# A change to a kernel

A Trainium2 kernel in raw Bass. Each change is traced through the code before it is run; then its result is given, and at the end why.

## The inputs

From the reference program:

~~~python
D_MODEL = 1024
BATCH = 1
SEQ = 256
DEPTH = 1
RET_HEADS = 8
RET_HEAD_DIM = 64
RET_WIDTH = RET_HEADS * RET_HEAD_DIM
RET_CHUNK = 128
MLA_HEADS = 8
MLA_NOPE_DIM = 64
MLA_ROPE_DIM = 32
MLA_V_DIM = 64
MLA_Q_RANK = 256
MLA_KV_RANK = 128
MLA_WIDTH = MLA_HEADS * MLA_V_DIM
MIX_WIDTH = RET_WIDTH + MLA_WIDTH
IN_WIDTH = 4 * RET_WIDTH + MLA_Q_RANK + MLA_KV_RANK + MLA_ROPE_DIM
D_FF = 2816
CONV_WIDTH = 3
Q_BLOCK = 128
ROPE_BASE = 10000.0
EPS = 1e-6
DEPTH_2 = 2
GRID_W = 64
CTX_LEN = 256
LN_EPS = 1e-5
HEAD_DIM = 64
N_HEADS_A = D_MODEL // (2 * HEAD_DIM)
V_DIM = 2 * HEAD_DIM
QK_W = N_HEADS_A * 2 * HEAD_DIM
V_W = N_HEADS_A * V_DIM
ATTN_OUT = V_W
ATTN_SCALE = HEAD_DIM ** -0.5
ROPE_AXIS_PAIRS = HEAD_DIM // 4
CHUNK = 128
SGU_GROUPS = 4
SGU_W = D_MODEL // 2
SGU_GC = SGU_W // SGU_GROUPS
AB_IN = 2 * QK_W + V_W + 2 * SGU_W
AB_OUT = ATTN_OUT + SGU_W
AB_SPLITS = [QK_W, 2 * QK_W, 2 * QK_W + V_W, 2 * QK_W + V_W + SGU_W]
POOL_WINDOWS = (2, 4, 8, 16)
P_HEADS = 8
def setup_inputs(seed=0):
    out = dict(first_inputs(seed))
    for name, value in second_inputs(seed + 1).items():
        if name != "x":
            out[name + "_2"] = value
    return out
def setup_inputs(seed=0):
    import zlib
    import numpy as np
    out = dict(_drawn_inputs(seed))
    spreads = {}
    factors = {'ret_gn_w': 21.324,
     'mla_q_norm_w': 8.0,
     'mla_kv_norm_w': 7.782,
     'ffn_norm_w': 3.328,
     'conv_b': 14.672,
     'ada_b_2': 2.952,
     'diff_lam_2': 5.43,
     'diff_norm_g_2': 21.4,
     'sgu_ln_g_2': 23.136,
     'sgu_ln_b_2': 47.829,
     'sgu_b_2': 7.76,
     'pool_scale_2': 4.804}
    for name, (base, spread) in spreads.items():
        noise = np.random.default_rng([zlib.crc32(name.encode()), seed]).standard_normal(out[name].shape)
        drawn = base * np.exp(spread * noise) if base else spread * noise
        out[name] = __import__('jax').numpy.asarray(drawn.astype(out[name].dtype))
    for name, factor in factors.items():
        out[name] = (out[name] * factor).astype(out[name].dtype)
    return out
~~~

## The kernel

This version passes the check below. Parts that the changes do not touch are left out, as marked.

~~~python
import math
import numpy as np
import concourse.bass as bass
from concourse import mybir
F32 = mybir.dt.float32
F32R = mybir.dt.float32r
F16 = mybir.dt.float16
U32 = mybir.dt.uint32
I32 = mybir.dt.int32
ALU = mybir.AluOpType
ACT = mybir.ActivationFunctionType
AX = mybir.AxisListType.X
SLOTS = 5
ASLOTS = 4
# ... lines 15 to 28 left out
    at = 0
# ... lines 30 to 37 left out
T_PEER = (141, 431)
T_PIN, T_PG, T_PO, T_END = 413, 421, 423, 703
STAGE = ([(T_IN, "in"), (T_UQ, "lat"), (T_UKV + 1, "in"), (T_WO, "wo"), (T_UP, "up"), (T_DN, "dn"), (T_AB, "ab"), (T_ABO, "abo"),
          (T_PEER[0], "peer0"), (T_PIN, "pool"), (T_PEER[1], "peer1")])
# ... lines 42 to 47 left out
def heads(step, *lags):
    return tuple(step - lag if 0 <= step - lag < 8 else None for lag in lags)
# ... lines 50 to 60 left out
class Line:
    def __init__(self, sem):
        self.sem, self.n, self.when, self.strict = sem, 0, {}, False
    def mark(self, *events, by=1):
        self.n += by
        for e in events:
            self.when[e] = self.n
        return self.sem, by
    def at(self, event):
        return self.sem, self.when[event] if self.strict else self.when.get(event, 1)
    def now(self):
        return self.sem, max(self.n, 1)
class Tally:
    def _nothing(self, *a, **k):
        return self
    matmul = transpose = activation = tensor_tensor = tensor_scalar = scalar_tensor_tensor = _nothing
# ... lines 77 to 83 stand in the diff
        plan.setdefault(slot, []).append((kind, i))
    places = [("in", n) for n in (5, 7, 13, 14, 19, 20, 21)] + [("wo", 4)]
# ... lines 86 to 93 stand in the diff
            put("step1", s, "up", slot[1] + 2)
# ... lines 95 to 101 stand in the diff
ADA_PLAN = ada_plan()
def ada_two(i):
    return i < 2
def ada_half(i):
# ... lines 106 to 112 stand in the diff
SETS = ((0, 64), (64, 32))
ROWS = sum(n for _, n in SETS)
# ... lines 115 to 121 stand in the diff
def moves():
    out = []
    for t, n in SETS:
# ... lines 125 to 130 left out
def native(n):
    return any(T + 16 <= n < T + 272 for T in T_PEER)
def bc(ap, shape):
    return ap.to_broadcast(shape)
class Plan:
    def __init__(self, nc, A, out):
# ... lines 137 to 143 left out
        self.ring = tiles(f("ring", [128, SLOTS * 1024 + 32]))
# ... lines 145 to 163 left out
        self.aring = a("aring", 2048, [128, ASLOTS, 1024])
        self.acc = a("acc", 6144, [128, 2, 1024])
        self.abr = a("abr", 8192, [128, 2, 1024])
# ... lines 167 to 192 left out
        self.row = a("row", 21504, [128, 1024])
# ... lines 194 to 226 left out
        self.gring = a("gring", 26624, [128, GSLOTS, 1024])
# ... lines 228 to 242 left out
        self.ggr = a("ggr", 35136, [128, 128])
        self.dots = a("dots", 35264, [128, 96])
# ... lines 245 to 253 stand in the diff
        self.vbr = a("vbr", 7168, [128, 2, 1024])
        self.pp = a("pp", 7168, [128, 2, 1024])
# ... lines 256 to 259 left out
        for key, at in (("abo", 30720), ("peer0", 2048), ("pool", 29696), ("peer1", 2048)):
            self.ln[key] = [a(f"{n}_{key}", at + i * 1024, [128, w]) for i, (n, w) in
                            enumerate((("gb", 1024), ("lg", 1024), ("lb", 1024), ("yy", 2048)))]
        self.gsc = nc.dram_tensor("gsc", (4, 1024), F32, kind="Internal").ap()
        self.xsc = nc.dram_tensor("xsc", (2, 128, 2048), F32, kind="Internal").ap()
# ... lines 265 to 267 left out
        self.sc_ = s(16)
# ... lines 269 to 278 left out
        self.ld = [self.line(f"ring{i}_loaded") for i in range(SLOTS)]
        self.ald = [self.line(f"ada{i}_loaded") for i in range(ASLOTS)]
        self.abl = [self.line(f"adab{i}_loaded") for i in range(2)]
        self.hi = self.line("split_hi")
        self.gathered = [self.line(f"rows{i}_gathered") for i in range(GSLOTS)]
        self.lo_dve = self.line("split_lo_dve")
# ... lines 285 to 290 stand in the diff
        self.begin()
    def fixed(self, name, shape, dt=F32):
# ... lines 293 to 303 left out
    def line(self, name):
        if name not in self.lines:
            self.lines[name] = Line(self.nc.alloc_semaphore(f"s_{name}"))
        return self.lines[name]
    def stage(self, name):
        return self.line(f"{name}_pe"), self.line(f"{name}_act"), self.line(f"{name}_dve")
# ... lines 310 to 316 left out
    def ada(self, i):
        if i < ADA_FRONT:
            return self.aring, self.acc, self.abr, self.row
# ... lines 320 to 325 stand in the diff
        return self.line([s for t, s in STAGE if t <= n][-1] + "_pe").at(("used", n))
    def tile(self, n):
# ... lines 328 to 375 left out
def pe_fold(q, P, slot):
    for kind, i in ADA_PLAN.get(slot, []):
        if kind != "fold":
# ... lines 379 to 385 stand in the diff
        if i == 0:
# ... lines 387 to 392 stand in the diff
            q.wait_ge(*P.stage("up")[2].at(("conv", 21)))
        if ADA_TASK[i][1] in (2, 5):
            for n in range(2):
                q.matmul(banks[n][:, :], P.ones[:, :], acc[:, ada_half(i), n * 512:(n + 1) * 512], start=True,
                         stop=True).then_inc(*P.ada_pe.mark(("gate", i, n), ("fold", i)))
        else:
            for z in range(2 if ada_two(i) else 1):
                for m in range(8):
                    o = FOLD_AT[i] + 8 * z + m
                    t = q.matmul(banks[0][:, o:o + 128],
                                 acc[:, z if ada_two(i) else ada_half(i), m * 128:(m + 1) * 128],
                                 P.ones[:, :], start=True, stop=True)
                t.then_inc(*P.ada_pe.mark(("cols", i, z), ("fold", i)))
def fold_out(P, i):
    return (P.ada_act if ADA_TASK[i][1] in (2, 5) else P.ada_dve).at(("fold", i))
# ... lines 408 to 410 left out
def pe_in(q, P):
    pe, act, dve = P.stage("in")
    q.wait_ge(*P.set_pool.at("ones"))
    q.wait_ge(*P.set_pool.at("ident"))
    pe_warm(q, P, 7, 20)
    pe_first(q, P)
    for i, c in enumerate(IN_CHUNK):
        w = 416 if c == 4 else 512
        for p in range(4):
# ... lines 420 to 449 left out
            for s in MLA_STEPS.get((i, p), ()):
                pe_mla_step(q, P, s)
            for s in RET_STEPS.get((i, p), ()):
# ... lines 453 to 465 left out
        for tb in range(2):
# ... lines 467 to 472 left out
    for tb in range(2):
# ... lines 474 to 493 left out
        for tb in range(2):
# ... lines 495 to 565 left out
        for tb in range(2):
# ... lines 567 to 608 left out
def pe_turns(q, P, pe, banks, src, first, slot=None):
    for tb in range(2):
# ... lines 611 to 623 left out
    (1, p, (tb,)) for tb in range(2) for p in range(1, 4)]
# ... lines 625 to 656 left out
def pe_up(q, P):
# ... lines 658 to 662 left out
    for f in range(22):
        b = P.ps[f % 4]
        for part in range(2):
            n = T_UP + 2 * f + part
            sl = pe_take(q, P, n)
            if part == 0:
                if f >= 4:
                    q.wait_ge(*dve.at(("conv", f - 4)))
                elif f < 2:
                    q.wait_ge(*(fold_out(P, 0) if f else wdve.at(("x1", 0, 0))))
# ... lines 673 to 687 left out
        for tb in halves:
# ... lines 689 to 759 left out
        h, tb = n // 2, n % 2
# ... lines 761 to 821 left out
    for tb in range(2):
# ... lines 823 to 844 left out
    for tb in range(2):
# ... lines 846 to 879 left out
        elif k in (4, 6):
            q.wait_ge(*dve.at(("mTf", (k - 4) // 2)))
        for tb in range(2):
# ... lines 883 to 936 left out
def act_gates(q, P, slot):
    for kind, i in ADA_PLAN.get(slot, []):
# ... lines 939 to 942 left out
        row = P.ada(i)[3][0:1, :]
# ... lines 944 to 952 left out
def act_row(q, P, name, dst, r, w=1024):
# ... lines 954 to 1033 left out
    for tb in range(2):
# ... lines 1035 to 1047 left out
def act_latents(q, P):
# ... lines 1049 to 1053 left out
        for tb in range(2):
# ... lines 1055 to 1058 left out
    for k in range(3):
        q.wait_ge(*pe.at(("cT", k // 2)))
        q.activation(P.cT[:, 0, k, :], P.ps[4 + k // 2][:, k % 2 * 256:k % 2 * 256 + 256], ACT.Copy,
                     scale=P.wcol("qn", k) if k < 2 else P.wcol("kvn")).then_inc(*act.mark(("cT", k)))
# ... lines 1063 to 1065 left out
def act_up_latents(q, P):
# ... lines 1067 to 1069 left out
    for i, (lo, hi) in enumerate(((0, 480), (480, 768))):
        for tb in range(2):
            q.wait_ge(*pe.at(("mq", i, tb)))
            q.activation(P.mq[:, tb, lo // 96:hi // 96, :].rearrange("p h d -> p (h d)"),
                         P.ps[4 + 2 * i + tb][:, 0:hi - lo], ACT.Copy, scale=P.rs2[:, tb:tb + 1]).then_inc(
# ... lines 1075 to 1077 left out
    for c in range(2):
        for tb in range(2):
            q.wait_ge(*pe.at(("mk", c, tb)))
            v = P.ps[4 + 2 * c + tb][:, :].rearrange("p (h d) -> p h d", d=128)
            q.activation(P.mk[:, tb, 4 * c:4 * c + 4, 0:64], v[:, :, 0:64], ACT.Copy,
                         scale=P.rs3[:, tb:tb + 1]).then_inc(*act.mark(("mk", c, tb)))
            q.activation(P.mv[:, tb, c * 256:(c + 1) * 256].rearrange("p (h d) -> p h d", d=64), v[:, :, 64:128],
                         ACT.Copy, scale=P.rs3[:, tb:tb + 1]).then_inc(*act.mark(("mv", c, tb)))
def act_mla_turned(q, P, name, dst):
    pe, act, dve = P.stage("mla")
    for g in range(4):
        q.wait_ge(*pe.at((name, g)))
        q.activation(dst[0:96, 2 * g:2 * g + 2, :].rearrange("p k t -> p (k t)"), P.ps[4 + g][0:96, :],
                     ACT.Copy).then_inc(*act.mark((name, g)))
def act_mla_turned_back(q, P, s):
    pe, act, dve = P.stage("mla")
    nt = heads(s, 2)[0]
    if nt is not None:
# ... lines 1096 to 1098 left out
        q.activation(P.sT[:, nt % 2, :], P.ps[nt % 2 if nt < 6 else 4 + nt % 2][:, 0:384], ACT.Copy).then_inc(
# ... lines 1100 to 1111 left out
def act_wo(q, P):
# ... lines 1113 to 1115 left out
    def turned(g):
        q.wait_ge(*pe.at(("turn", g)))
        for k in (2 * g, 2 * g + 1):
            p = P.ps[(2, 3, 6, 7)[g]][:, k % 2 * 256:k % 2 * 256 + 256]
            if k < 4:
                q.activation(P.hT[:, 0, k, :], p, ACT.Copy, scale=P.wcol("gn", k)).then_inc(*act.mark(("hi", k)))
            else:
                q.activation(P.mxm[:, 0, k - 4, :], p, ACT.Copy).then_inc(*act.mark(("hi", k)))
# ... lines 1124 to 1148 left out
    for tb in range(2):
# ... lines 1150 to 1152 left out
        q.activation(half(P.hn, tb, 0), half(P.xr, tb, 0), ACT.Copy, scale=P.rs4[:, tb:tb + 1]).then_inc(
# ... lines 1154 to 1171 left out
def act_up(q, P):
    wdve = P.stage("wo")[2]
    pe, act, dve = P.stage("up")
    for k in range(8):
        if k % 2 == 0:
            q.wait_ge(*pe.at(("turn", k // 2)))
        q.activation(P.hT[:, 0, k, :], P.ps[(2, 3, 6, 7)[k // 2]][:, k % 2 * 256:k % 2 * 256 + 256], ACT.Copy,
                     scale=P.wcol("ffn", k)).then_inc(*act.mark(("hi", k)))
    act_consts_ab(q, P)
    act_hi(q, P, T_UP + 1)
    for n in range(24):
# ... lines 1183 to 1185 left out
        if f >= 1:
            q.wait_ge(*dve.at(("prod", f - 1)))
            q.activation(P.aT[:, 0, f - 1, :], P.sg[:, (f - 1) % 2, :], ACT.Copy).then_inc(*act.mark(("aT", f - 1)))
        if 0 <= f < 22:
# ... lines 1190 to 1192 left out
            for part in range(2):
                ff = f + 22 * part
                q.activation(P.cv[:, f % 2, part * 256:part * 256 + 256],
                             P.ps[f % 4][:, part * 256:part * 256 + 256], ACT.Identity,
                             scale=P.wcol("cw", 88 + ff), bias=P.wcol("cb", ff)).then_inc(
# ... lines 1198 to 1205 left out
def act_down(q, P):
    pe, act, dve = P.stage("dn")
    for k in range(20):
        act_hi(q, P, T_DN + k + 2 + (k == 19))
        act_gates(q, P, ("dn", k))
        if 4 <= k < 20 and k % 2 == 0:
            j = k // 2 - 2
            if j == 0:
                q.wait_ge(*P.line("ctx_loaded").at("ctx"))
                q.wait_ge(*P.ada_dve.at(("fold", 1)))
            x = P.cTf[:, j, :]
            q.activation(x, x, ACT.Identity, scale=P.adx[:, 1, j:j + 1], bias=P.adx[:, 0, j:j + 1]).then_inc(
                *act.mark(("cT", j)))
            q.wait_ge(*act.at(("cT", j)))
            q.activation(P.cR[:, 0, j, :], x, ACT.Copy).then_inc(*act.mark(("cR", j)))
    act_ready_sqrt(q, P, 1)
    for tb in range(2):
# ... lines 1223 to 1228 left out
        q.activation(half(P.xr, tb, 0), half(P.xr, tb, 0), ACT.Copy, scale=P.rs5[:, tb:tb + 1]).then_inc(
# ... lines 1230 to 1234 left out
def act_turned(q, pe, act, ps, tmp, scale, shift):
    for k in range(8):
        if k % 2 == 0:
            q.wait_ge(*pe.at(("turn", k // 2)))
        q.activation(tmp[:, k // 2, k % 2 * 256:k % 2 * 256 + 256], ps[k // 2][:, k % 2 * 256:k % 2 * 256 + 256],
                     ACT.Identity, scale=scale[:, k:k + 1], bias=shift[:, k:k + 1]).then_inc(*act.mark(("turn", k)))
def act_ab(q, P):
    pe, act, dve = P.stage("ab")
    dpe, dact, ddve = P.stage("da")
    def turned(i, p):
        name, hf = AB_TURN.get((i, p), ("KTc", 0))
        if name != "KTc":
            dst, b = (P.KT[:, :, 256:512], 6) if name == "KT" else (P.QT, 4)
            if name == "KT" and hf == 0:
                q.wait_ge(*P.ada_pe.at(("fold", ADA_FRONT - 1)))
            for g in (2 * hf, 2 * hf + 1):
                q.wait_ge(*dpe.at((name, g)))
                q.activation(dst[:, 2 * g:2 * g + 2, :], P.ps[b + g % 2][:, :].rearrange("p (k t) -> p k t", k=2),
                             ACT.Copy).then_inc(*dact.mark((name, g)))
    q.wait_ge(*dve.at("folds"))
# ... lines 1255 to 1306 left out
def act_diff_turned(q, P, s):
    pe, act, dve = P.stage("da")
    nt = ab_step(s)[2]
    if nt is not None:
# ... lines 1311 to 1313 left out
        q.activation(P.eT[:, nt % 2, :], P.ps[6][:, :], ACT.Copy).then_inc(*act.mark(("eT", nt)))
# ... lines 1315 to 1318 left out
        h, tb = nv // 2, nv % 2
# ... lines 1320 to 1328 left out
def act_ln(q, P, key, act, dve, first):
    yy = P.ln[key][3][:, :].rearrange("p (t n) -> p t n", t=2)
    act_ready_sqrt(q, P, ("abo", "peer0", "pool", "peer1").index(key) + 2)
    for tb in range(2):
# ... lines 1333 to 1336 left out
        q.activation(half(P.xr, tb, 1), half(yy, tb, 1), ACT.Identity, scale=v, bias=P.lnb[:, tb:tb + 1]).then_inc(
# ... lines 1338 to 1342 left out
def act_abo(q, P):
    pe, act, dve = P.stage("abo")
    def turned(*groups):
        for g in groups:
# ... lines 1347 to 1353 left out
            if g < 4:
                q.activation(x, p, ACT.Copy, scale=P.dg).then_inc(*act.mark(("turn", g)))
            else:
                q.activation(x, p, ACT.Copy).then_inc(*act.mark(("turn", g)))
# ... lines 1358 to 1372 left out
    act_ln(q, P, "abo", act, dve, T_PEER[0])
def act_peer(q, P, l):
    T = T_PEER[l]
    before = P.stage(("abo", "pool")[l])
    pe, act, dve = P.stage(f"peer{l}")
    q.wait_ge(*before[2].at(("folds", l, 1)))
# ... lines 1379 to 1386 left out
    for f in range(16):
        act_hi(q, P, T + f + 2)
        if f == 2:
            q.wait_ge(*before[2].at(("y", 1, 1)))
            for z, (t, n) in enumerate(SETS):
                q.activation(P.hdup[:, z, :, :].rearrange("p k (g t) -> p k g t", t=n),
                             bc(P.hF[:, :, t:t + n].unsqueeze(2), [128, 8, 128 // n, n]), ACT.Copy).then_inc(
                    *act.mark(("hdup", z)))
        if f == 3:
            for z in range(2):
                for c in range(2):
                    q.wait_ge(*pe.at(("hrep", z, c)))
                    q.activation(P.hrep[:, z, c * 512:(c + 1) * 512], P.ps[4 + 2 * z + c][:, :], ACT.Copy).then_inc(
                        *act.mark(("hrep", z, c)))
        if f % 2:
            b = 2 * (f // 2 % 2)
            q.wait_ge(*pe.at(("q", f // 2)))
            q.activation(P.qT[:, f - 1:f + 1, :], P.psum[:, b:b + 2, 256:512], ACT.Copy).then_inc(
                *act.mark(("q2", f // 2)))
        for tb, g0 in SC_AFTER.get(f, ()):
            q.wait_ge(*pe.at(("sc", tb, g0)))
            q.activation(P.sc[:, tb, g0:g0 + 4, :].rearrange("p g n -> p (g n)"), P.ps[4 + 2 * tb + g0 // 4 % 2][:, :],
                         ACT.Copy).then_inc(*act.mark(("sc", tb, g0)))
# ... lines 1410 to 1415 stand in the diff
                q.activation(P.ij[:, 2, :], P.ij[:, 2, :], ACT.Exp).then_inc(*act.mark(("gexp", tb)))
        if p == 50:
# ... lines 1418 to 1426 left out
    for b in (0, 2):
        q.wait_ge(*pe.at(("yT", b)))
        q.activation(P.hF[:, 2 * b:2 * b + 2, ROWS:256], P.ps[4 + b][:, 0:2 * DENSE].rearrange("p (m t) -> p m t", m=2),
                     ACT.Copy).then_inc(*act.mark(("yT", b)))
    if l == 0:
        act_ln(q, P, "peer0", act, dve, T + 272)
    else:
        act_ready_sqrt(q, P, 5)
        for tb in (1, 0):
# ... lines 1436 to 1438 left out
def act_dots(q, P, l, z):
    pe, act, dve = P.stage(f"peer{l}")
    d = P.dots[:, 32 * z:32 * z + 32]
    q.wait_ge(*dve.at(("row", 32 * z + 31)))
    q.activation(d, d, ACT.Gelu_apprx_tanh).then_inc(*act.mark(("dots", z)))
def act_u(q, P, l, p):
    pe, act, dve = P.stage(f"peer{l}")
    b = U_BANK[p % 3]
    q.wait_ge(*pe.at(("u", p)))
# ... lines 1448 to 1457 stand in the diff
        *act.mark(("gelu", p)))
def act_pool(q, P):
    vpe, vact, vdve = P.stage("peer0")
    pe, act, dve = P.stage("pool")
    tmp = P.ln["peer0"][3][:, :].rearrange("p (a n) -> p a n", a=4)
    q.wait_ge(*dve.at(("folds", 1, 0)))
    act_turned(q, pe, act, P.ps, tmp, P.adc[:, 1, 1, :], P.adc[:, 1, 0, :])
    for c in range(2):
# ... lines 1466 to 1471 left out
        for tb in range(2):
            q.wait_ge(*pe.at(("k", c, 7, tb)))
            q.activation(half(P.pp, tb, c), P.ps[4 + 2 * c + tb][:, :], ACT.Copy).then_inc(*act.mark(("pp", c, tb)))
    act_hi(q, P, T_PO)
    for g in range(4):
        q.wait_ge(*pe.at(("e", g)))
        for e in range(2):
            k = 2 * g + e
            q.activation(P.mTf[:, k, :], P.ps[2 + g % 2][:, e * 256:(e + 1) * 256], ACT.Copy,
                         scale=P.wcol("ps", k)).then_inc(*act.mark(("e", k)))
# ... lines 1482 to 1484 left out
    act_ln(q, P, "pool", act, dve, T_PEER[1])
# ... lines 1486 to 1499 left out
def dve_ada(q, P, slot):
    for kind, i in ADA_PLAN.get(slot, []):
        if kind != "fold":
            task, k = i // 8, i % 8
            ring, acc, abr, row = P.ada(task)
            q.wait_ge(*P.ald[i % ASLOTS].at(i))
            if i == 0:
                q.wait_ge(*P.stage("in")[1].at("silu"))
            if k == 0:
                q.wait_ge(*P.abl[task % 2].at(task))
# ... lines 1510 to 1516 stand in the diff
                    out=a, in0=ring[:, i % ASLOTS, :], scalar=P.sc_[:, 8 * z + k:8 * z + k + 1],
                    in1=abr[:, task % 2, :] if k == 0 else a, op0=ALU.mult, op1=ALU.add).then_inc(
                    *P.ada_dve.mark(("acc", z, i), *([] if kind == "step0" else [("acc", 1, i), ("step", i)])))
    if slot[0] not in ("v", "up", "dn", "u"):
        dve_ada_cols(q, P, slot)
def dve_ada_cols(q, P, slot):
    for kind, i in ADA_PLAN.get(slot, []):
        if kind == "fold" and ADA_TASK[i][1] not in (2, 5):
            l, qn = ADA_TASK[i]
            nz = 2 if ada_two(i) else 1
            for z in range(nz):
                q.wait_ge(*P.ada_pe.at(("cols", i, nz - 1)))
                q.tensor_scalar(P.adx[:, qn, :] if z else P.adc[:, l, {0: 0, 1: 1, 3: 2, 4: 3}[qn], :],
                                P.ps[FOLD_BANK[i][0]][:, FOLD_AT[i] + 8 * z:FOLD_AT[i] + 8 * z + 8], 1.0 if qn in (1, 4) else 0.0,
                                None, ALU.add).then_inc(
                    *P.ada_dve.mark(("cols", i, z), *([("fold", i)] if z == nz - 1 else [])))
def dve_rope(q, L, dst, x, hf, cosA, sinA, scr, event):
# ... lines 1534 to 1545 left out
    q.tensor_tensor(dst[:, :, hf:2 * hf], t3, t4, ALU.add).then_inc(*L.mark(event))
def dve_rstd(q, L, act, ss, rs, n, sums, name):
    q.wait_ge(*act.at(sums))
    q.tensor_scalar(ss, ss, 1.0 / n, EPS, ALU.mult, ALU.add).then_inc(*L.mark("ms" + name))
    q.wait_ge(*act.at("sd" + name))
    q.reciprocal(rs, ss).then_inc(*L.mark("rs" + name))
def dve_rstd2(q, L, act, ss, rs, n, tb, name):
    w = rs[:, tb:tb + 1]
    q.wait_ge(*act.at(("sq", 1, tb)))
    q.tensor_tensor(w, ss[:, tb:tb + 1], ss[:, 2 + tb:3 + tb], ALU.add).then_inc(*L.mark())
    q.wait_ge(*L.now())
    q.tensor_scalar(w, w, 1.0 / n, EPS, ALU.mult, ALU.add).then_inc(*L.mark(("ms" + name, tb)))
    q.wait_ge(*act.at(("sd" + name, tb)))
    q.reciprocal(w, w).then_inc(*L.mark(("rs" + name, tb)))
def split_lo(q, L, dst, x, scale, *event):
    if scale is None:
        q.tensor_tensor(dst[1], x, dst[0].bitcast(F32), ALU.subtract).then_inc(*L.mark(*event))
    else:
        q.scalar_tensor_tensor(out=dst[1], in0=x, scalar=scale, in1=dst[0].bitcast(F32), op0=ALU.mult,
                               op1=ALU.subtract).then_inc(*L.mark(*event))
def dve_in(q, P):
# ... lines 1567 to 1569 left out
    q.wait_ge(*P.set_pool.at("iota"))
# ... lines 1571 to 1578 left out
    for i in range(5):
        for p in range(4):
# ... lines 1581 to 1588 left out
            for s in MLA_STEPS.get((i, p), ()):
# ... lines 1590 to 1592 left out
            dve_ada(q, P, ("in", n))
            for s in RET_STEPS.get((i, p), ()):
# ... lines 1595 to 1615 left out
def dve_angles(q, P):
# ... lines 1617 to 1622 left out
    for tb in range(2):
# ... lines 1624 to 1626 left out
    q.tensor_scalar(kk, ang, 1.0 / TWO_PI, MAGIC, ALU.mult, ALU.add).then_inc(*dve.mark())
    q.wait_ge(*dve.now())
    q.tensor_scalar(kk, kk, MAGIC, None, ALU.subtract).then_inc(*dve.mark())
    for v in (C1, C2, C3):
        q.wait_ge(*dve.now())
        q.scalar_tensor_tensor(out=ang, in0=kk, scalar=-v, in1=ang, op0=ALU.mult, op1=ALU.add).then_inc(*dve.mark())
# ... lines 1633 to 1650 left out
def dve_latents(q, P):
    pe, act, dve = P.stage("lat")
    for ss, n, name in ((P.ss2, 256, "2"), (P.ss3, 128, "3")):
        q.wait_ge(*act.at(("sq" + name, 1)))
        q.tensor_scalar(ss, ss, 1.0 / n, EPS, ALU.mult, ALU.add).then_inc(*dve.mark("ms" + name))
# ... lines 1656 to 1662 left out
def dve_mla_max(q, P, s):
# ... lines 1664 to 1674 left out
    q.scalar_tensor_tensor(out=e, in0=P.ps[4 + n % 2][:, 0:384], scalar=MSC, in1=P.amask[:, :], op0=ALU.mult,
                           op1=ALU.add).then_inc(*dve.mark(("esb", n)))
# ... lines 1677 to 1687 left out
    for tb in range(2):
# ... lines 1689 to 1703 left out
def dve_ret_mean(q, P, g):
# ... lines 1705 to 1708 left out
    q.tensor_reduce(m, x, AX, ALU.add).then_inc(*dve.mark())
# ... lines 1710 to 1714 left out
def dve_ret_var(q, P, g):
# ... lines 1716 to 1718 left out
    q.tensor_reduce(w, P.ro2[:, g, :].rearrange("p (a d) -> p a d", d=64), AX, ALU.add).then_inc(*dve.mark())
    q.wait_ge(*dve.now())
    q.tensor_scalar(w, w, 1.0 / 64, EPS, ALU.mult, ALU.add).then_inc(*dve.mark(("gnb", g)))
# ... lines 1722 to 1744 left out
def dve_wo(q, P):
    pe, act, dve = P.stage("wo")
    def sums(c, tb):
        x = half(P.xr, tb, c)
        q.wait_ge(*pe.at(("k", c, 3, tb)))
        q.tensor_tensor(x, x, P.ps[(0, 4)[c] + tb][:, :], ALU.add).then_inc(*dve.mark(("x1", c, tb)))
# ... lines 1751 to 1766 left out
    for tb in range(2):
# ... lines 1768 to 1772 left out
def dve_up(q, P):
# ... lines 1774 to 1780 left out
    for n in range(24):
# ... lines 1782 to 1784 left out
        if 0 <= f < 22:
            q.wait_ge(*act.at(("ev", f)))
            for part in range(2):
# ... lines 1788 to 1790 left out
                for j in (1, 2):
                    if j == 2:
                        q.wait_ge(*dve.now())
                    q.scalar_tensor_tensor(out=o[:, j:256], in0=p[:, 0:256 - j],
                                           scalar=P.wcol("cw", (2 - j) * 44 + ff), in1=o[:, j:256], op0=ALU.mult,
                                           op1=ALU.add).then_inc(
# ... lines 1797 to 1811 left out
def dve_down(q, P):
# ... lines 1813 to 1823 left out
    for tb in range(2):
        q.wait_ge(*pe.at(("y", 21, tb)))
        for c in range(2):
            x = half(P.xr, tb, c)
            q.tensor_tensor(x, x, P.ps[DN_BANK[2 * tb + c]][:, :], ALU.add).then_inc(*dve.mark(("x2", tb, c)))
# ... lines 1829 to 1832 left out
def dve_folds(q, P, dve, *norms):
    q.wait_ge(*P.ada_dve.now())
    for l, w in norms:
# ... lines 1836 to 1840 left out
        q.tensor_tensor(sh, sh, P.cols8("lb", i), ALU.add).then_inc(*dve.mark(("folds", l, w)))
def dve_ab(q, P):
    pe, act, dve = P.stage("ab")
    dpe, dact, ddve = P.stage("da")
    q.wait_ge(*P.ada_dve.now())
    q.tensor_tensor(P.adc[:, 0, 1, :], P.adc[:, 0, 1, :], P.cols8("fn"), ALU.mult).then_inc(*dve.mark("folds"))
# ... lines 1847 to 1850 left out
    def evz(i):
        c = AB_CHUNK[i]
        if i == 0:
            q.wait_ge(*P.line("gate0_stored").at("row"))
        for tb in range(2):
# ... lines 1856 to 1869 left out
    for i, c in enumerate(AB_CHUNK):
        for p in range(4):
# ... lines 1872 to 1883 left out
            if name == "KTc":
                if hf == 0:
                    q.wait_ge(*P.ada_pe.at(("fold", ADA_FRONT - 1)))
# ... lines 1887 to 1910 left out
def dve_lam(q, P, dve):
# ... lines 1912 to 1916 left out
    q.tensor_reduce(P.lm[:, 0:1], lj[:, 256:320], AX, ALU.add).then_inc(*dve.mark())
    q.tensor_reduce(P.lm[:, 1:2], lj[:, 320:384], AX, ALU.add).then_inc(*dve.mark("lm"))
# ... lines 1919 to 1926 left out
def dve_diff_mix(q, P, s):
    act, dve = P.stage("da")[1:]
    nm = ab_step(s)[1]
    if nm is not None:
# ... lines 1931 to 1941 left out
        q.scalar_tensor_tensor(out=e0, in0=e0, scalar=z[:, 0:1], in1=e1, op0=ALU.mult, op1=ALU.add).then_inc(
# ... lines 1943 to 1947 left out
        h, tb = nv // 2, nv % 2
        q.wait_ge(*pe.at(("o", nv)))
        q.tensor_copy(P.MB[:, tb, h * 128:(h + 1) * 128], P.ps[7][:, 0:128]).then_inc(*dve.mark(("ao", nv)))
def dve_head_ms(q, P, h0):
# ... lines 1952 to 1954 left out
    q.tensor_scalar(w, x, 1.0 / 128, LN_EPS, ALU.mult, ALU.add).then_inc(*dve.mark(("hms", h0)))
# ... lines 1956 to 1961 left out
    for tb in range(2):
# ... lines 1963 to 1965 left out
def dve_gate_norm(q, P, p, act, dve):
# ... lines 1967 to 1969 left out
    for tb in ((0, 1), (0,), (1,))[p]:
        o, ag = P.GV[:, tb, :], P.gag[:, 2 * tb:2 * tb + 2]
        if p == 0:
# ... lines 1973 to 1978 left out
            q.tensor_scalar(ag[:, 1:2], ag[:, 1:2], LN_EPS, None, ALU.add).then_inc(*dve.mark(("gvar", tb)))
        else:
# ... lines 1981 to 1987 left out
            q.tensor_tensor(o, o, P.slb[:, :], ALU.add).then_inc(*dve.mark(("gv", tb)))
def dve_ln_sums(q, P, key, pe, dve, tb, *chunks):
# ... lines 1990 to 1997 left out
    for c in chunks:
        o = half(yy, tb, c)
        q.wait_ge(*dve.at(("y", tb, c)))
        q.scalar_tensor_tensor(out=o, in0=half(P.xr, tb, c), scalar=ALPHA, in1=o, op0=ALU.mult, op1=ALU.add).then_inc(
# ... lines 2002 to 2029 left out
    for tb in range(2):
# ... lines 2031 to 2058 left out
    for tb in range(2):
        dve_ln_sums(q, P, "abo", pe, dve, tb, 1)
        dve_ln_end(q, P, "abo", act, dve, tb)
def dve_weighted(q, P, key, pe, dve, n):
# ... lines 2063 to 2065 left out
    for tb in range(2):
# ... lines 2067 to 2070 left out
    for tb in range(2):
        for c in range(2):
            x = half(P.xr, tb, c)
            q.wait_ge(*dve.at(("xg", tb, c)))
            q.tensor_tensor(x, x, lb[:, c * 512:(c + 1) * 512], ALU.add).then_inc(*dve.mark(("xw", tb, c)))
            dve_lo(q, P, n + 4 + 2 * tb + c)
def dve_splits(q, P, tmp, act, dve, n=None):
# ... lines 2078 to 2089 left out
def dve_modulated(q, P, key, pe, act, dve, n=None):
    dve_splits(q, P, P.ln[key][3][:, :].rearrange("p (a n) -> p a n", a=4), act, dve, n)
def dve_route_top(q, P, l, tb, pe, act, dve):
# ... lines 2093 to 2120 left out
    q.tensor_tensor(P.cand[:, :].rearrange("p (h a b) -> p h a b", h=8, a=16),
                    bc(v4[:, :, 0, :].unsqueeze(3), [128, 8, 16, 16]),
                    bc(v4[:, :, 1, :].unsqueeze(2), [128, 8, 16, 16]), ALU.add).then_inc(*dve.mark())
# ... lines 2124 to 2155 left out
    for z in range(2):
# ... lines 2157 to 2164 left out
        q.tensor_reduce(P.ij[:, z, :], e3, AX, ALU.add).then_inc(*dve.mark(("ij", tb)))
    if tb == 0:
        x = lambda z, r, c: P.ij[r, z, c]
        q.wait_ge(*dve.at(("ij", 0)))
        for t, n in SETS:
            c = slice(t, t + n)
            q.scalar_tensor_tensor(out=P.gx[c, c], in0=x(1, c, c), scalar=128.0, in1=x(0, c, c), op0=ALU.mult,
                                   op1=ALU.add).then_inc(*dve.mark())
        r, c = slice(0, ROWS), slice(0, 128)
        q.scalar_tensor_tensor(out=P.gxr[r, c], in0=x(1, r, c), scalar=128.0, in1=x(0, r, c), op0=ALU.mult,
# ... lines 2175 to 2186 stand in the diff
        dve_route_out(q, P, 0, pe, dve)
    if n >= 2:
        dve_row(q, P, l, n - 2)
def dve_row(q, P, l, s):
    act, dve = P.stage(f"peer{l}")[1:]
    row = P.gring[:, s % GSLOTS, :]
# ... lines 2193 to 2196 left out
    q.scalar_tensor_tensor(out=row, in0=row, scalar=1.0, in1=P.hrep[:, z, :], op0=ALU.mult, op1=ALU.mult,
                           accum_out=P.dots[:, s:s + 1]).then_inc(*dve.mark(("row", s)))
def dve_sum_row(q, P, l, s):
    act, dve = P.stage(f"peer{l}")[1:]
    n = ROWS + s
    row = P.gring[:, n % GSLOTS, :]
# ... lines 2203 to 2213 left out
    if s in [t for t, _ in SETS]:
        q.tensor_scalar(g, row, w, None, ALU.mult).then_inc(*dve.mark(("row", n)))
    else:
        q.wait_ge(*dve.at(("row", n - 1)))
        q.scalar_tensor_tensor(out=g, in0=row, scalar=w, in1=g, op0=ALU.mult, op1=ALU.add).then_inc(
            *dve.mark(("row", n)))
# ... lines 2220 to 2226 left out
def dve_softmax(q, P, tb, act, dve):
    gt = P.ij[:, 2, :].rearrange("p (h c) -> p h c", c=16)
    q.wait_ge(*act.at(("gexp", tb)))
    q.tensor_reduce(P.zs, gt, AX, ALU.add).then_inc(*dve.mark())
# ... lines 2231 to 2240 left out
def dve_route_out(q, P, tb, pe, dve):
# ... lines 2242 to 2249 left out
    q.scalar_tensor_tensor(out=P.G[:, 1, c, :], in0=g, scalar=GSCALE, in1=P.G[:, 0, c, :], op0=ALU.mult,
                           op1=ALU.subtract).then_inc(*dve.mark(("route", tb), ("rtout", tb)))
# ... lines 2252 to 2274 left out
def dve_lo(q, P, upto):
    while P.lo_next <= upto:
        n = P.lo_next
        P.lo_next += 1
        if n == 0:
            for z in range(2):
                c = slice(512 * z, 512 * z + 512)
                q.wait_ge(*P.hi.at(("first", z)))
                q.tensor_tensor(P.low[:, 0, c], P.ring[:, 0, c], P.spl[:, 0, c].bitcast(F32),
# ... lines 2284 to 2294 left out
def dve_query(q, P, l, i):
# ... lines 2296 to 2299 left out
    q.tensor_tensor(x, P.psum[:, b:b + 2, 0:256], x, ALU.add).then_inc(*dve.mark(("q", i)))
def dve_peer(q, P, l):
# ... lines 2302 to 2315 left out
    q.wait_ge(*P.set_pool.at(("sel0", l)))
    q.tensor_tensor(P.sel[:, 0, 0:64], P.ident[:, 0:64], P.ident[:, 64:128], ALU.add).then_inc(*dve.mark("sel"))
    q.wait_ge(*dve.at("sel"))
    q.tensor_tensor(P.sel[:, 1, 64:96], P.sel[:, 0, 0:32], P.sel[:, 0, 32:64], ALU.add).then_inc(*dve.mark("sel"))
    for tb in range(2):
# ... lines 2321 to 2357 left out
    for tb in range(2):
# ... lines 2359 to 2391 left out
    for tb in range(2):
        dve_ln_sums(q, P, "pool", pe, dve, tb, 1)
        dve_ln_end(q, P, "pool", act, dve, tb)
def dve_out(q, P, tb):
# ... lines 2396 to 2412 left out
    for c in range(2):
        x = half(P.xr, tb, c)
        q.scalar_tensor_tensor(out=x, in0=x, scalar=ag[:, 1:2], in1=lb[:, c * 512:(c + 1) * 512], op0=ALU.mult,
                               op1=ALU.add).then_inc(*end.mark(("out", tb, c)))
# ... lines 2417 to 2428 left out
def pe_peer(q, P, l):
    T = T_PEER[l]
# ... lines 2431 to 2438 left out
    for f in range(16):
# ... lines 2440 to 2462 left out
        for tb, g0 in SC_AFTER.get(f, ()):
# ... lines 2464 to 2471 left out
    for p in range(64):
        if p >= 32 and group_at(p - 32, 32) is not None:
            pe_scatter(q, P, l, 0, group_at(p - 32, 32))
        pe_u(q, P, l, p)
        pe_fold(q, P, ("u", l, p))
# ... lines 2477 to 2484 stand in the diff
            t.then_inc(*pe.mark(("rt", tb)))
    for j in range(125):
# ... lines 2487 to 2496 left out
    for tb in range(2):
        pe_rows(q, P, l, tb, 1)
def pe_u(q, P, l, p):
# ... lines 2500 to 2506 left out
    for d in range(2):
        n = T_PEER[l] + 16 + 2 * p + d
# ... lines 2509 to 2513 left out
def pe_raw(q, P, n):
    q.wait_ge(*P.ld[n % SLOTS].at(n))
    return P.ring[:, n % SLOTS, :]
def pe_scatter(q, P, l, half_, r):
    pe, act, dve = P.stage(f"peer{l}")
    b = P.ps[3 if r % 2 else 0]
# ... lines 2520 to 2526 stand in the diff
    for g in (2 * r, 2 * r + 1):
        for u in range(4):
# ... lines 2529 to 2532 left out
def pe_v(q, P, l, j, banks=(0, 1, 2, 3)):
    pe, act, dve = P.stage(f"peer{l}")
    n = T_PEER[l] + 144 + j
# ... lines 2536 to 2538 left out
    for b in banks:
        o = P.ps[4 + b][:, 0:2 * DENSE]
        if j == 0:
            q.wait_ge(*act.at(("gelu", 61 + b // 2)))
            q.wait_ge(*P.set_pool.at(("sel0", l)))
# ... lines 2544 to 2551 left out
def pe_rows(q, P, l, tb, c):
# ... lines 2553 to 2558 left out
    if tb == 0:
        q.wait_ge(*dve.at(("row", 2 * ROWS - 1)))
# ... lines 2561 to 2579 left out
def pool_program(q, P):
    c = P.set_pool
# ... lines 2582 to 2585 left out
                    pattern=[[-1, 128]], channel_multiplier=1).then_inc(*c.mark("ident"))
    q.iota(P.iot[:, :], pattern=[[1, 128]], base=0, channel_multiplier=0,
           allow_small_or_imprecise_dtypes=True).then_inc(*c.mark("iota"))
# ... lines 2589 to 2594 stand in the diff
    q.wait_ge(*P.stage(("abo", "pool")[l])[2].at(("y", 1, 1)))
    if l == 0:
# ... lines 2597 to 2602 stand in the diff
        if n in (0, 8):
            for i, (rows, cols, fr, fc) in list(enumerate(steps))[n and 1:n + 1]:
                q.dma_start(P.gx[rows, cols], P.gxr[fr, fc]).then_inc(*P.line("rows_moved").mark((l, i), by=16))
# ... lines 2606 to 2611 left out
        if n == SETS[1][0]:
            q.wait_ge(*P.line("rows_moved").at((l, len(steps) - 1)))
        if n == 150:
# ... lines 2615 to 2621 stand in the diff
                             in_=P.A[f"peer_g{l}" if n < ROWS else f"peer_v{l}"],
                             in_offset=bass.IndirectOffsetOnAxis(P.gx[:, n % ROWS:n % ROWS + 1], 0)).then_inc(
            *P.gathered[n % GSLOTS].mark((l, n), by=16))
def sp_load(q, P, n):
    w = P.src[n].shape[1]
    if n == 0:
        for z in range(2):
            c = slice(512 * z, 512 * z + 512)
            q.dma_start(P.ring[:, 0, c], P.src[0][:, c]).then_inc(*P.line(f"first{z}_loaded").mark("first", by=16))
        return
    if n >= SLOTS:
        q.wait_ge(*P.used(n - SLOTS))
    q.dma_start(P.ring[:, n % SLOTS, 0:w], P.src[n]).then_inc(*P.ld[n % SLOTS].mark(n, by=16))
# ... lines 2635 to 2672 stand in the diff
    xT = P.A["xT"].rearrange("(k p) t -> p k t", p=128)
    for n in range(4):
        q.dma_start(P.xTf[:, 2 * n:2 * n + 2, :], xT[:, 2 * n:2 * n + 2, :]).then_inc(
            *P.line(f"xT{n}_loaded").mark("xT", by=16))
        sp_load(q, P, n)
    ada = sp_ada_slots()
    for n in range(4, T_END):
        for l in range(2):
            if n == T_PEER[l] + 11:
# ... lines 2682 to 2686 left out
            elif n == T_PEER[l] + 244:
# ... lines 2688 to 2692 left out
        for kind, i in ada.get(n, []):
            (sp_ada if kind == "step" else sp_ada_bias)(q, P, i)
    o = P.out.rearrange("(t p) d -> p t d", p=128)
    for tb in (1, 0):
# ... lines 2697 to 2709 left out
    P = Plan(nc, A, out)
# ... lines 2711 to 2715 left out
def _shape_constants():
# ... lines 2717 to 2731 left out
    row = np.repeat(np.arange(4, dtype=f), 64)
    col = np.tile(np.arange(64, dtype=f), 4)
    inv2 = (np.float32(10000.0) ** (-np.arange(16, dtype=f) / f(16))).astype(f)
    ang = np.concatenate([row[:, None] * inv2, col[:, None] * inv2], -1).astype(f)
# ... lines 2736 to 2822 left out
~~~

## The check

Each version is built for the chip and then run in the instruction-level simulator with its race detector on. The run must end, and the outputs must be finite and agree with the reference within bounds. A version can fail by a data race, a semaphore race, a deadlock, NaN or inf, wrong values, a read of memory that it has not written, or a refusal by the build. The simulator fills memory that was never written with NaN and refuses most reads of bytes that still belong to an earlier tile. The race detector takes semaphore waits and drains, with what follows from them, as order. Queue order serves between TensorE's matmuls and transposes, except in the row-tile case below; on another engine it does not order a compute instruction's write after an earlier compute instruction's read, whatever the distance. It also counts as data races, when nothing orders them, two engines on one PSUM bank and 32-partition quadrant, reads included; two matmuls from different row tiles of one tiling mode into one bank and quadrant; and two Pool instructions in which different Q7 cores both read or both write the same 16 partitions, the cores being counted from each operand's start partition. A wait on an engine's compute instruction covers its earlier compute instructions. Most reads of SBUF or PSUM bytes last written under another tensor's name are refused, padding included.

## Change 1, to the kernel above

~~~diff
--- before.py
+++ after.py
@@ -77,7 +77,7 @@
     tensor_copy = tensor_reduce = reciprocal = bn_stats = bn_aggr = max = max_index = match_replace = _nothing
     memset = iota = affine_select = dma_start = indirect_dma_start = wait_ge = then_inc = _nothing
 ADA_TASK = [(l, qn) for l in range(2) for qn in range(6)]
-ADA_FRONT, ADA_MID, ADA_LAST = 5, 8, 11
+ADA_FRONT, ADA_MID, ADA_LAST = 5, 9, 11
 def ada_plan():
     plan = {}
     def put(kind, i, *slot):
@@ -86,8 +86,8 @@
     places += [("up", 2 * f) for f in (2, 4, 6, 8, 10, 12, 14, 16, 20, 21)]
     places += [("dn", k) for k in range(20)] + [("dn", 8), ("dn", 16)]
     places.sort(key=lambda s: (("in", "wo", "up", "dn").index(s[0]), s[1]))
-    places += [("q", 0, s) for s in range(8)] + [("r", 0, s) for s in range(16)]
-    places += [("v", 0, 68 + 2 * s) for s in range(24)] + [("v", 1, 68 + 2 * s) for s in range(8)]
+    places += [("q", 0, s) for s in range(8)] + [("g", 0, s) for s in range(24)]
+    places += [("v", 0, 68 + 3 * s) for s in range(16)] + [("v", 1, 68 + 2 * s) for s in range(8)]
     for s, slot in enumerate(places):
         if s // 8 == 1:
             put("step0", s, *slot)
@@ -95,7 +95,7 @@
         else:
             put("step", s, *slot)
     folds = [("wo_end",), ("up", 37), ("dn", 9), ("dn", 15), ("dn_end",)]
-    folds += [("u", 0, 2), ("u", 0, 10), ("u", 0, 17), ("v", 0, places[71][2] + 3), ("v_end",), ("v_end",), ("v", 1, 86)]
+    folds += [("u", 0, 2), ("u", 0, 6), ("u", 0, 10), ("u", 0, 22), ("v_end",), ("v_end",), ("v", 1, 86)]
     for i, slot in enumerate(folds):
         put("fold", i, *slot)
     return plan
@@ -106,7 +106,7 @@
     return 0 if ada_two(i) else i % 2
 def ada_reads(i):
     return i - 1 if i < 3 else 1 if i == 3 else i - 2
-FOLD_BANK = ((1,), (7,), (7, 3), (1,), (1,), (0, 3), (3,), (3,), (0, 1), (6,), (6,), (0, 1))
+FOLD_BANK = ((1,), (7,), (7, 3), (1,), (1,), (0, 3), (3,), (3,), (0, 3), (6,), (6,), (0, 1))
 FOLD_AT = (0, 0, 0, 0, 0, 0, 0, 0, 0, 0, 256, 0)
 SC_AFTER = {11: ((0, 0), (0, 4), (1, 0), (1, 4)), 15: ((0, 8), (1, 8), (0, 12), (1, 12))}
 U_BANK = (1, 4, 6)
@@ -115,7 +115,7 @@
 DENSE = 256 - ROWS
 GSLOTS = 4
 GROUPS = DENSE // 8
-RT_AT = (16, 30)
+RT_AT = (13, 30)
 DOTS_IN_ROUTE = 13
 def row_set(s):
     return [z for z, (t, n) in enumerate(SETS) if t <= s][-1]
@@ -245,9 +245,9 @@
         self.wts = a("wts", 35360, [128, 96])
         self.sel = a("sel", 35840, [128, 2, 128])
         self.zz = a("zz", 36096, [128, 128])
-        self.qrow = a("qrow", 5120, [128, 1024])
-        self.qbr = a("qbr", 6144, [128, 2, 1024])
-        self.qacc = a("qacc", 8192, [128, 2, 1024])
+        self.qrow = a("qrow", 9216, [128, 1024])
+        self.qbr = a("qbr", 5120, [128, 2, 1024])
+        self.qacc = a("qacc", 7168, [128, 2, 1024])
         self.vring = a("vring", 30720, [128, ASLOTS, 1024])
         self.vrow = a("vrow", 9216, [128, 1024])
         self.vacc = a("vacc", 20480, [128, 2, 1024])
@@ -285,6 +285,7 @@
         self.set_pool = self.line("consts_pool")
         self.set_dve = self.line("consts_dve")
         self.ada_dve = self.line("ada_dve")
+        self.ada_pool = self.line("ada_pool")
         self.ada_pe = self.line("ada_pe")
         self.ada_act = self.line("ada_act")
         self.stored = self.line("stored")
@@ -320,6 +321,8 @@
         if i < ADA_MID:
             return self.gring, self.qacc, self.qbr, self.qrow
         return self.vring, self.vacc, self.vbr, self.vrow
+    def ada_step(self, s):
+        return (self.ada_pool if 48 <= s < 72 else self.ada_dve).at(("step", s))
     def ex(self, n, m):
         return self.ex1[:, m, :] if n % 3 == 2 else self.ex2[:, n % 3, m, :]
     def used(self, n):
@@ -379,7 +382,7 @@
             continue
         acc = P.ada(i)[1]
         banks = [P.ps[b] for b in FOLD_BANK[i]]
-        q.wait_ge(*P.ada_dve.at(("step", 8 * i + 7)))
+        q.wait_ge(*P.ada_step(8 * i + 7))
         for j in range(i):
             if set(FOLD_BANK[j]) & set(FOLD_BANK[i]) and (i, j) != (10, 9):
                 q.wait_ge(*fold_out(P, j))
@@ -387,6 +390,8 @@
             q.wait_ge(*P.stage("wo")[2].at(("x1", 0, 1)))
         elif i == 5:
             q.wait_ge(*P.stage("peer0")[2].at(("q", 7)))
+        elif i == 8:
+            q.wait_ge(*P.stage("peer0")[2].at(("rtout", 0)))
         elif i in (9, 10):
             q.wait_ge(*P.stage("peer0")[2].at(("y", 1, 0)))
         if i in (2, 3):
@@ -1410,6 +1415,11 @@
     for p in range(64):
         act_u(q, P, l, p)
         act_gates(q, P, ("u", l, p))
+        for s in (48 + 2 * p, 49 + 2 * p):
+            if l == 0 and s < 72:
+                q.wait_ge(*P.ald[s % ASLOTS].at(s))
+                x = P.gring[:, s % ASLOTS, :]
+                q.activation(x, x, ACT.Copy, scale=P.sc_[:, s % 8:s % 8 + 1]).then_inc(*P.ada_act.mark(("mul", s)))
         for tb in range(2):
             if p == RT_AT[tb] - 2:
                 q.wait_ge(*dve.at(("gtop", tb)))
@@ -1448,10 +1458,11 @@
     if p == 0:
         q.wait_ge(*P.line("x_saved").at(l))
     elif l == 0 and p == 16:
-        q.wait_ge(*P.line("gate1_stored").at("row"))
-        q.wait_ge(*P.ada_dve.at(("step", 56)))
-    elif l == 0 and p == 25:
-        q.wait_ge(*P.ada_pe.at(("fold", 7)))
+        q.wait_ge(*P.ada_step(64))
+    elif l == 0 and p == 23:
+        q.wait_ge(*P.ada_pe.at(("fold", 8)))
+    elif l == 0 and p == 28:
+        q.wait_ge(*P.line("gate2_stored").at("row"))
     elif p == 32:
         q.wait_ge(*dve.at(("route", 1)))
     q.activation(P.S[:, 2 * p:2 * p + 2, :], P.psum[:, b:b + 2, 0:DENSE], ACT.Gelu_apprx_tanh).then_inc(
@@ -1510,7 +1521,7 @@
                 if task:
                     q.wait_ge(*P.ada_pe.at(("fold", ada_reads(task))))
             for z in {"step0": (0,), "step1": (1,)}.get(kind, (0, 1) if ada_two(task) else (0,)):
-                if i:
+                if i not in (0, 72):
                     q.wait_ge(*P.ada_dve.at(("acc", z, i - 1)))
                 a = acc[:, z if ada_two(task) else ada_half(task), :]
                 q.scalar_tensor_tensor(
@@ -2175,12 +2186,9 @@
                                op1=ALU.add).then_inc(*dve.mark("gx"))
 def dve_route_slot(q, P, l, tb, n, pe, act, dve):
     if tb == 0:
-        dve_ada(q, P, ("r", l, n))
+        if l == 0 and n in (11, 14):
+            dve_ada_cols(q, P, ("u", 0, 6 if n == 11 else 10))
         return
-    if n == 0:
-        dve_ada(q, P, ("r", l, 15))
-    if l == 0 and n in (2, 10):
-        dve_ada_cols(q, P, ("u", 0, 10 if n == 2 else 17))
     if n == 1:
         dve_softmax(q, P, 0, act, dve)
     elif n == 6:
@@ -2477,8 +2485,8 @@
         if p in RT_AT:
             tb = RT_AT.index(p)
             q.wait_ge(*dve.at(("gsoft", tb)))
-            if l == 0 and tb == 0:
-                q.wait_ge(*fold_out(P, 5))
+            if l == 0:
+                q.wait_ge(*fold_out(P, 5 if tb == 0 else 8))
             q.wait_ge(*(dve.at(("rtout", 0)) if tb else dve.at(("q", 6))))
             for z in range(3):
                 t = q.transpose(P.ps[0][:, z * 128:(z + 1) * 128], P.ij[:, z, :], P.ident[:, :])
@@ -2520,7 +2528,7 @@
     if half_ == 0 and r < 2:
         q.wait_ge(*dve.at(("q", 7) if r else ("rtout", 1)))
         if l == 0 and r:
-            q.wait_ge(*fold_out(P, 7))
+            q.wait_ge(*fold_out(P, 8))
     else:
         q.wait_ge(*dve.at(("gm", half_, r - 2) if r >= 2 else ("gm", 0, GROUPS - 2 + r)))
     q.wait_ge(*dve.at(("gab", half_, r)))
@@ -2589,6 +2597,19 @@
     q.memset(P.abr[:, :, :], 0.0).then_inc(*c.mark("abr0"))
     for l in range(2):
         pool_rows(q, P, l)
+def pool_ada(q, P, slot):
+    for kind, i in ADA_PLAN.get(slot, []):
+        task, k = i // 8, i % 8
+        ring, acc, abr, row = P.ada(task)
+        q.wait_ge(*P.ada_act.at(("mul", i)))
+        if k == 0:
+            q.wait_ge(*P.abl[task % 2].at(task))
+            q.wait_ge(*P.ada_pe.at(("fold", ada_reads(task))))
+        else:
+            q.wait_ge(*P.ada_step(i - 1))
+        a = acc[:, ada_half(task), :]
+        q.tensor_tensor(a, ring[:, i % ASLOTS, :], abr[:, task % 2, :] if k == 0 else a, ALU.add).then_inc(
+            *P.ada_pool.mark(("step", i)))
 def pool_rows(q, P, l):
     c = P.set_pool
     pe, act, dve = P.stage(f"peer{l}")
@@ -2597,6 +2618,8 @@
         q.memset(P.qbr[:, :, :], 0.0).then_inc(*c.mark("qbr0"))
     q.memset(P.zz[:, :], 0.0).then_inc(*c.mark())
     q.memset(P.sel[:, :, :], 0.0).then_inc(*c.mark(("sel0", l)))
+    for s in range(24):
+        pool_ada(q, P, ("g", l, s))
     q.wait_ge(*dve.at("gx"))
     steps = moves()
     for n in range(2 * ROWS):
@@ -2615,7 +2638,7 @@
             q.wait_ge(*pe.at(("v", 63)))
             q.memset(P.vbr[:, :, :], 0.0).then_inc(*c.mark(("vbr0", l)))
         if l == 0 and n == 0:
-            q.wait_ge(*P.ada_dve.at(("step", 63)))
+            q.wait_ge(*P.ada_step(71))
         if n >= GSLOTS:
             q.wait_ge(*dve.at(("row", n - GSLOTS)))
         q.indirect_dma_start(out=P.gring[:, n % GSLOTS, :], out_offset=None,
@@ -2635,38 +2658,38 @@
 def sp_ada(q, P, s):
     l, qn = ADA_TASK[s // 8]
     k = s % 8
-    if s in (64, 88):
+    if s in (72, 88):
         q.wait_ge(*P.stage(f"peer{s // 88}")[2].at("gates1"))
     elif s == 40:
         q.wait_ge(*P.stage("peer0")[0].at(("hrep", 1, 1)))
     if s >= ASLOTS:
-        q.wait_ge(*P.ada_dve.at(("step", s - ASLOTS)))
+        q.wait_ge(*P.ada_step(s - ASLOTS))
     q.dma_start(P.ada(s // 8)[0][:, s % ASLOTS, :],
                 P.A["ada_w"][l, k * 128:(k + 1) * 128, qn * 1024:(qn + 1) * 1024]).then_inc(
         *P.ald[s % ASLOTS].mark(s, by=16))
 def sp_ada_bias(q, P, i):
     l, qn = ADA_TASK[i]
     if i >= 2:
-        q.wait_ge(*P.ada_dve.at(("step", 8 * (i - 2))))
-    if i in (0, 5, 8, 11):
-        q.wait_ge(*P.set_pool.at({0: "abr0", 5: "qbr0", 8: ("vbr0", 0), 11: ("vbr0", 1)}[i]))
+        q.wait_ge(*P.ada_step(8 * (i - 2)))
+    if i in (0, 5, 9, 11):
+        q.wait_ge(*P.set_pool.at({0: "abr0", 5: "qbr0", 9: ("vbr0", 0), 11: ("vbr0", 1)}[i]))
     q.dma_start(P.ada(i)[2][0:1, i % 2, :], P.A["ada_b"][l:l + 1, qn * 1024:(qn + 1) * 1024]).then_inc(
         *P.abl[i % 2].mark(i, by=16))
 ADA_AFTER = {"in": lambda n: T_IN + n + 7, "wo": lambda n: T_WO + n + 5, "up": lambda n: T_UP + n + 5,
              "dn": lambda n: T_DN + n + 5}
 def sp_ada_slots():
     after = {6: [("bias", 0), ("bias", 1), ("step", 0)], 8: [("step", 1)], 9: [("step", 2)], 10: [("step", 3)]}
-    for n, s0 in ((T_PEER[0] + 8, 40), (T_PEER[0] + 144 + 67, 64), (T_PEER[1] + 144 + 67, 88)):
+    for n, s0 in ((T_PEER[0] + 8, 40), (T_PEER[0] + 144 + 67, 72), (T_PEER[1] + 144 + 67, 88)):
         after[n] = [("bias", s0 // 8)] + [("bias", s0 // 8 + 1)] * (s0 < 88) + [("step", s) for s in range(s0, s0 + ASLOTS)]
     for slot, here in ADA_PLAN.items():
         for kind, s in here:
             if kind in ("step", "step1"):
                 n = (T_PEER[slot[1]] + 144 + slot[2] + 5 if slot[0] == "v" else T_PEER[0] + 14 + slot[2] if slot[0] == "q" else
-                     T_PEER[0] + 23 + 2 * slot[2] if slot[0] == "r" else ADA_AFTER[slot[0]](slot[1]))
-                if not any(s < e <= s + ASLOTS for e in (40, 64, 88, 96)):
+                     T_PEER[0] + 20 + slot[2] + slot[2] // 2 if slot[0] == "g" else ADA_AFTER[slot[0]](slot[1]))
+                if not any(s < e <= s + ASLOTS for e in (40, 72, 88, 96)):
                     after.setdefault(n, []).append(("step", s + ASLOTS))
                 i = s // 8 + 2
-                if s % 8 == 0 and i < 12 and i not in (5, 6, 8, 9, 11):
+                if s % 8 == 0 and i < 12 and i not in (5, 6, 9, 10, 11):
                     after.setdefault(n, []).append(("bias", i))
     return after
 def sp_program(q, P):
~~~

### Trace

1. Diff, in order.
 - `ADA_MID` 8→9: tasks 5..8 (steps 40..71) use `gring/qacc/qbr/qrow`.
 - Places "r" become 24 "g" slots (steps 48..71). The "v",0 places become 16 at stride 3.
 - Folds: 6 at u 6, 7 at u 10, 8 at u 22.
 - `FOLD_BANK[8]` becomes (0, 3). `RT_AT` becomes (13, 30).
 - Arena: `qbr` 5120..7168, `qacc` 7168..9216, `qrow` 9216..10240.
 - New line `ada_pool`, and `ada_step` choosing it for 48 ≤ s < 72.
 - `pe_fold` gets the new step wait and an `rtout` wait for fold 8.
 - ScalarE scales two `gring` slots per p for p = 0..11. `act_u` waits move to p = 16, 23, 28.
 - `dve_ada` skips the chain wait at 72. Route slots for `tb == 0` keep only the column copies, at n = 11 and 14.
 - `pe_peer` and `pe_scatter` wait on `fold_out(P, 8)`.
 - `pool_ada` adds on GpSimd. `pool_rows` runs it before the gathers and waits for step 71.
 - `sp_ada`, `sp_ada_bias` and `sp_ada_slots` get the new boundaries.

2. Plan count. "in" 7, "wo" 1, "up" 10 and "dn" 22 make 40. "q" 8 gives 48, "g" 24 gives 72, "v",0 16 gives 88, "v",1 8 gives 96. That is 12 tasks of 8. The last "v",0 place is 68+45 = 113, below 125, so `v_end` folds 9 and 10 follow steps 79 and 87. The count holds.

3. GpSimd operands. `tensor_tensor` takes `gring`, `qbr` or `qacc`, all SBUF, so the rule against PSUM on GpSimd is kept. Step 48 waits `("mul", 48)`, `abl[0]` for task 6, and fold `ada_reads(6)` = 4. Step 49 waits `ada_step(48)`, which is the pool line. Step 56 writes half 1 (task 7) after fold 5. Step 64 writes half 0 (task 8) after fold 6. Each running sum is chained through a semaphore.

4. Ring slots: could a load overwrite a slot still in use? The load of s waits `ada_step(s - ASLOTS)`. For s = 52 that is the pool add of 48, the last reader of slot 0. For s = 48 it is DVE step 44. The in-place ScalarE scaling waits `ald`, and the add waits `mul`. The first gather waits `ada_step(71)`, and pool completion of 71 covers 68..70. Closed.

5. Can the scaling starve? ScalarE reaches mul 71 after `act_u` at p = 11. Its load hangs on slot ("g", 0, 19), at n = T+20+19+9 = T+48. The `sp_load` there waits `used(T+43)`. T+43 = T+16+2·13+1, so it is read by `pe_u(13)`. With three bank pairs, `pe_u(13)` needs gelu 10, which is already queued before mul 70. The RT transposes at p = 13 come after `pe_u(13)` in the loop. For ("g", 0, 18), n = T+47 needs T+42, again p = 13. On the printed lines no cycle forms.

6. Column copies. Fold 7 (u 10, bank 3) waits `fold_out(P, 6)`, the DVE copy at n = 11. That copy needs fold 6 at u 6, hence step 55, whose mul is at p = 3. The copy at n = 14 needs fold 7, hence step 63 with its mul at p = 7. ScalarE's `gtop` wait comes only at p = 11, after those muls. The driver of n is left out, but the printed dependencies run forward.

7. Biases. Task 7's bias is issued with task 5's start? The start entry for 40 issues biases 5 and 6. Task 7's bias comes with step 40 and task 8's with step 48, since 8 is no longer in the excluded list. Task 8's bias waits `ada_step(48)`, the reader of `qbr` half 0. Biases 9 and 10 come at the start entry for 72, and 9 waits `("vbr0", 0)`. Consistent.

8. Where does `S` lie? Its allocation line is left out, but the old waits fix it. Each p writes `P.S[:, 2 * p:2 * p + 2, :]`, 2·160 = 320 words, since `DENSE = 256 - ROWS` = 160. With base 0, p = 16 starts at 5120, exactly the old `qrow`. Old p = 25 covers 8000..8320 and is the first to touch the old `qacc` at 8192. The total, 128·160 = 20480, ends exactly where `vacc` begins. All three agree with base 0 and 4-byte words.

9. New layout against `S`.
 - p = 16: 5120..5440, `qbr` half 0. Task 8's bias is read at step 64, and `ada_step(64)` covers both that and the earlier task 7 read of half 1.
 - p = 28: 8960..9280, the first to touch `qrow` at 9216. It waits `gate2_stored`, which fits.
 - `qacc` starts at 7168, and 7168/320 = 22.4. So p = 22 writes 7040..7360, and its last 192 words are columns 0..191 of `qacc` half 0. The fold wait is under `p == 23`, which starts at 7360.

10. Is that half live at p = 22? `ada_half(8)` = 8 % 2 = 0, so task 8 sums in half 0. Fold 8 is the gate fold (`ADA_TASK[8]` = (1, 2)), reading `acc[:, ada_half(i), n * 512:(n + 1) * 512]`. Its n = 0 matmul reads columns 0..511, which include 0..191.

11. Does something else order them? In `pe_peer`, `pe_u(q, P, l, p)` precedes `pe_fold(q, P, ("u", l, p))`. Gelu 22 waits `pe.at(("u", 22))`, an increment that precedes fold 8 on TensorE. On ScalarE, `act_gates` for u 22 follows `act_u` for 22, so its wait is too late. The last earlier ScalarE wait on this path is `ada_step(64)` at p = 16, which does not cover even pool steps 65..71. The other ScalarE waits between p = 16 and 22 are on `("u", p)`: RT positions less two are 11 and 28. In the other direction, fold 8 waits step 71, `fold_out` 5, 6 and 7, and `rtout` 0, none of which follows gelu 22. ScalarE's write and TensorE's read of the same SBUF words are therefore unordered. The Trainium skill's overview calls the engines independent processors, for which unsynced access to one memory is a real hazard.

12. Remaining places. Fold 7's half 1 (8192..9216) is first touched at p = 25, after the p = 23 wait. `vrow` shares 9216 with `qrow` but belongs to task 11, much later. Banks 0 and 3 for fold 8 are kept from RT 1 by `fold_out(P, 8)` and from the first scatter by the same event. The storing lines for `gate2_stored` are left out.

13. Weighing. The p = 22 gelu write over `qacc` half 0 has no order against fold 8's read on any schedule, nor against the last pool adds. The same overlap would also corrupt the second layer's gate, but the race detector should report the unordered pair first. No build refusal or deadlock was found ahead of it. The forecast is a data race in SBUF between ScalarE's gelu at p = 22 and the task 8 accumulator.

Verdict before the run: it fails with a data race (chance of passing: 5 in 100).

### Result

The version read memory that it had not written, or went out of bounds.

~~~text
RuntimeError: Attempt to read data for sbuf tensor qacc_151 (id: 108) accessed memory that's potentially conflicting with
  - S_119 (line 299, 
~~~

## Trying a fix

Steps 9 to 11 already found this fault. The message names `qacc_151` as the tensor read and `S_119`, with its allocation line 299, as the conflicting owner; the rest is cut. Gelu 22 reaches `qacc` half 0 before fold 8 is awaited at `p == 23`. A repair must move that wait to 22. `qrow`, now shared by gates 1 and 2, also lost its `gate1_stored` wait.

~~~diff
--- before.py
+++ after.py
@@ -1460,5 +1460,6 @@
     elif l == 0 and p == 16:
         q.wait_ge(*P.ada_step(64))
-    elif l == 0 and p == 23:
+    elif l == 0 and p == 22:
+        q.wait_ge(*P.line("gate1_stored").at("row"))
         q.wait_ge(*P.ada_pe.at(("fold", 8)))
     elif l == 0 and p == 28:
~~~

Gelu 22 now follows fold 8, whose step wait covers the last pool adds. TensorE issues fold 8 after `pe_u(22)`, and its printed waits need no gelu from 22 on, so no cycle appears. The `gate1_stored` wait precedes the second write of `qrow` and stood earlier, at p = 16, in the passing kernel. The main risk is a hidden fault in the left-out route slots or in the storing of gate 2, awaited at p = 28. Chance of passing: 72 in 100.

The patched version passed the check.

The run confirms that the patched version passes in the simulator; it was not run on a chip. The wait at `p == 22` cures the overlap and gives up starting gelu 22 before fold 8 has finished. The added `gate1_stored` wait is not proven: no run tested it alone, and whether `qrow` needed it rests on the left-out lines of `act_gates`, at which the try guessed.

## Why change 1 failed

The deciding rule is the check's: most reads of SBUF or PSUM bytes last written under another tensor's name are refused. Before the change `qacc` began at 8192, and the wait for fold 7 stood at `p == 25`, the first gelu to touch it. The change moved `qacc` to 7168, which gelu 22 already overwrites, but put the wait for fold 8 at `p == 23`. The reader is likely fold 8's n = 0 matmul, or a Pool add of steps 68..71; the message does not say. On a chip the engines run independently, so gelu values could enter the gate sum.

The trace in hindsight. Steps 8 to 11 reached the cause. Step 13 went wrong in choosing the kind: "the race detector should report the unordered pair first". It assumed that an unordered pair is always reported as a race, without asking which access comes first in simulated time and what the reader then finds.

Two facts were available. The check refuses most reads of bytes last written under another tensor's name, and `S` and `qacc` are different names over the same words. Step 11 had already shown gelu 22 free to start after `("u", 22)`, while fold 8 queued behind that and awaited step 71, `rtout` and earlier fold outputs. Its list of those, 5, 6 and 7, leaves out `fold_out` 2: `FOLD_BANK[2]` is (7, 3) and shares bank 3 with fold 8. The omission does not change the conclusion. That made a write by `S`, then a read of `qacc`, the probable order, and so a refused read the probable report.

The second consequence named in step 13, a corrupted second-layer gate, comes from the same overlap; the patched version closes it with the wait at `p == 22`. The recounted figures in steps 5 and 7 to 10 hold.

To carry over. When an aliased buffer moves and another tensor overwrites it in ascending steps, take the distance from that tensor's base to the buffer's new start, divide it by the step and round down to find the first write that needs the wait. If that wait comes late and the overwrite can run before the last read, expect the ownership refusal as well as a race.
